# A change to a kernel

A Trainium2 kernel in Tile. Each change is traced through the code before it is run; then its result is given, and at the end why.

## The inputs

From the reference program:

~~~python
D_MODEL = 1024
BATCH = 1
SEQ = 512
DEPTH = 1
HEAD_DIM = 64
RET_HEADS = 8
NSA_HEADS = 8
NSA_KV_HEADS = 2
NSA_GROUP = NSA_HEADS // NSA_KV_HEADS
D_RET = RET_HEADS * HEAD_DIM
D_NSA = NSA_HEADS * HEAD_DIM
D_MIX = D_RET + D_NSA
D_KV = NSA_KV_HEADS * HEAD_DIM
N_BRANCH = 3
RET_CHUNK = 128
ROPE_THETA = 10000.0
CMP_BLOCK = 32
CMP_STRIDE = 16
CMP_HIDDEN = 256
SLC_BLOCK = 64
SLC_TOPK = 16
SLC_QBLOCK = 64
WIN_SIZE = 512
WIN_QBLOCK = 128
EPS = 1e-6
NEG = -1e30
FORCE_BONUS = 1e4
IN_WIDTHS = (D_RET, D_RET, D_RET, D_RET,
             D_NSA, D_NSA,
             D_KV, D_KV, D_KV, D_KV, D_KV, D_KV,
             N_BRANCH * NSA_HEADS)
D_IN = sum(IN_WIDTHS)
SPLIT_POINTS = [int(s) for s in np.cumsum(IN_WIDTHS)[:-1]]
kernel_name = "hymba_retnet_nsa_layer"
_first_inputs = setup_inputs
_narrow_inputs = setup_inputs
~~~

The reference program's inputs, by name, type and shape:

~~~text
x: float32 [1, 512, 1024]
norm_w: float32 [1, 1024]
w_in: float32 [1, 1024, 3864]
ret_norm_w: float32 [1, 8, 64]
q_norm_w: float32 [1, 64]
k_norm_cmp: float32 [1, 64]
k_norm_slc: float32 [1, 64]
k_norm_win: float32 [1, 64]
cmp_pos_k: float32 [1, 32, 64]
cmp_w1_k: float32 [1, 2048, 256]
cmp_w2_k: float32 [1, 256, 64]
cmp_pos_v: float32 [1, 32, 64]
cmp_w1_v: float32 [1, 2048, 256]
cmp_w2_v: float32 [1, 256, 64]
b_gate: float32 [1, 24]
w_out: float32 [1, 1024, 1024]
~~~

## The kernel

This version passes the check below.

~~~python
from contextlib import ExitStack
import numpy as np
import concourse.bass as bass
import concourse.tile as tile
from concourse import mybir
from concourse._compat import with_exitstack
F32 = mybir.dt.float32
F32R = mybir.dt.float32r
AF = mybir.ActivationFunctionType
ALU = mybir.AluOpType
AX = mybir.AxisListType
P = 128
T = 512
NT = 4
DM = 1024
KT = 8
HD = 64
EPS = 1e-6
NEG = -1e30
NCMP = 31
RQ, RK, RV, RG, NQ, NG, CK, SK, WK, GL = 0, 512, 1024, 1536, 2048, 2560, 3072, 3328, 3584, 3840
FILL_A = 1250.0
FILL_R0 = 2000.0
FILL_R1 = 2000.0
C_NEG = 0
C_CAU = C_NEG + 128
C_CMK = C_CAU + 128
C_ROWV = C_CMK + 128
C_BLK = C_ROWV + 4
C_FOLD = C_BLK + 4
C_COS = C_FOLD + 64
C_SIN = C_COS + 128
C_GQ = C_SIN + 256
C_GK = C_GQ + 32
C_END = C_GK + 32
R_QW, R_KC, R_KS, R_KW, R_BG = 0, 64, 128, 192, 256
R_END = 280
def shape_constants():
    c = np.zeros((P, C_END), np.float32)
    p = np.arange(P)
    c[:, C_NEG:C_NEG + 128] = np.where(p[None, :] <= p[:, None], 0.0, NEG)
    c[:, C_CAU:C_CAU + 128] = (p[None, :] >= p[:, None])
    n = np.arange(32)
    for i in range(NT):
        t = i * P + p
        ok = (16 * n[None, :] + 31 <= t[:, None]) & (n[None, :] < NCMP)
        c[:, C_CMK + 32 * i:C_CMK + 32 * i + 32] = np.where(ok, 0.0, NEG)
        c[:, C_ROWV + i] = t >= 31
    c[:, C_BLK:C_BLK + 4] = (p[:, None] // 32 == np.arange(4)[None, :])
    c[:, C_FOLD:C_FOLD + 64] = (p[:, None] % 64 == np.arange(64)[None, :])
    half = HD // 2
    ex = (np.arange(half, dtype=np.float32) / np.float32(half)).astype(np.float64)
    inv = (10000.0 ** (-ex)).astype(np.float32)
    t = np.arange(T, dtype=np.float32)
    ang = (t[:, None] * inv[None, :]).astype(np.float32).astype(np.float64)
    cos, sin = np.cos(ang), np.sin(ang)
    sin2 = np.concatenate([-sin, sin], 1)
    lg = np.log1p(-np.exp2(-5.0 - np.arange(8))).astype(np.float32).astype(np.float64)
    gq = np.exp(lg[None, :] * (np.arange(T) + 1.0)[:, None])
    gk = np.exp(-lg[None, :] * (np.arange(T) + 1.0)[:, None]) * HD ** -0.5
    for off, a in ((C_COS, cos), (C_SIN, sin2), (C_GQ, gq), (C_GK, gk)):
        w = a.shape[1]
        c[:, off:off + NT * w] = a.reshape(NT, P, w).transpose(1, 0, 2).reshape(P, NT * w)
    return c
@with_exitstack
def layer_kernel(ctx: ExitStack, tc: tile.TileContext, x, norm_w, w_in, w_out, ret_w, rowp, colp,
                 w1k, w2k, w1v, w2v, idc, cst, out):
    nc = tc.nc
    sb = ctx.enter_context(tc.tile_pool(name="sb", bufs=1))
    ps = ctx.enter_context(tc.tile_pool(name="ps", bufs=1, space=bass.MemoryType.PSUM))
    cnt = [0]
    SBB = {"B": 8, "P": 2, "raw": 2, "wh": 4, "wl": 4, "hlh": 3, "qn": 2, "sq": 3, "oS": 3, "kn": 2,
           "PTh": 2, "PTl": 2, "ss": 4, "rs": 4, "ss8": 3, "rs8": 3, "sm4": 3, "r4": 3, "mx4": 4}
    PSB = {"acc": 3, "S": 2, "T": 2, "O": 1}
    use = {}
    def S(shape, tag, dt=F32):
        use[tag] = max(use.get(tag, 0), int(np.prod(shape[1:])) * 4 * SBB.get(tag, 1))
        cnt[0] += 1
        return sb.tile(shape, dt, tag=tag, name=f"{tag}_{cnt[0]}", bufs=SBB.get(tag, 1))
    def PS(tag):
        cnt[0] += 1
        return ps.tile([P, 512], F32, tag="ps" + tag, name=f"ps{tag}_{cnt[0]}", bufs=PSB[tag])
    def mm(o, lhsT, rhs, start, stop):
        nc.tensor.matmul(o, lhsT, rhs, start=start, stop=stop)
    def f(ap):
        return ap.bitcast(F32)
    def bc(ap, d):
        return ap[:, :, None].to_broadcast([P, ap.shape[1], d])
    V, A, G = nc.vector, nc.scalar, nc.gpsimd
    units = []
    def add_units(src, c0, us, how):
        v = src.rearrange("(k p) c -> p k c", p=P)
        for a, u in enumerate(us):
            units.append((v[:, 4 * u:4 * u + 4, c0:c0 + 256], how[2 * a:2 * a + 2]))
    STREAM = [(w_in, CK, "PPVV"), (w_in, SK, "VPVP"), (w1k, 0, "VPVPVPVP"), (w_in, NQ, "VPVP"),
              (w1v, 0, "VPVPVPVP"), (w_in, WK, "VPVP"),
              (w_in, NG, "PPPP"), (w_in, NQ + 256, "PPVP"), (w_in, NG + 256, "PPPP"), (w_in, RK, "PVPV"),
              (w_in, RQ, "VVPV"), (w_in, RV, "PVPP"), (w_in, RG, "PPPP"), (w_in, RG + 256, "PPPP"),
              (w_in, RV + 256, "PPPP"), (w_in, RK + 256, "PVPV"), (w_in, RQ + 256, "VVPV")]
    for src, c0, how in STREAM:
        add_units(src, c0, range(len(how) // 2), how)
    for u in range(2):
        for c0 in range(0, DM, 256):
            add_units(w_out, c0, [u], "PV")
    raws = []
    ready = []
    pos = [0, 0]
    def load_unit():
        if pos[0] < len(units):
            raw = S([P, 4, 256], "raw")
            ap, how = units[pos[0]]
            nc.sync.dma_start(raw, ap)
            pos[0] += 1
            raws.append((raw, how))
    def prep_unit():
        if not raws:
            load_unit()
        raw, how = raws.pop(0)
        for a in range(2):
            wh = S([P, 2, 256], "wh", F32R)
            wl = S([P, 2, 256], "wl", F32R)
            r = raw[:, 2 * a:2 * a + 2]
            A.copy(wh, r)
            eng = V if how[a] == "V" else G
            eng.tensor_tensor(wl, r, f(wh), op=ALU.subtract)
            ready.append((wh, wl))
    def next_unit():
        while len(ready) < 3 and (raws or pos[0] < len(units)):
            prep_unit()
        return ready.pop(0)
    xr = x.rearrange("(t p) c -> t p c", p=P)
    xs = [S([P, 1024], "B") for _ in range(NT)]
    identt = S([P, P], "ident")
    nwr = S([1, 1024], "P")
    nc.sync.dma_start(xs[0], xr[0])
    nc.scalar.dma_start(identt, idc)
    nc.scalar.dma_start(nwr, norm_w)
    nc.sync.dma_start(xs[1], xr[1])
    load_unit()
    nc.sync.dma_start(xs[2], xr[2])
    nc.sync.dma_start(xs[3], xr[3])
    load_unit()
    cs = S([P, C_END], "cst")
    nc.sync.dma_start(cs, cst)
    ident = identt[:, :]
    fold = cs[:, C_FOLD:C_FOLD + 64]
    mhalf = S([P, 8], "mhalf")
    G.memset(mhalf, -0.5)
    ones = S([1, P], "ones")
    G.memset(ones, 1.0)
    nwp = [PS("S"), PS("S")]
    for b in range(2):
        mm(nwp[b], ones, nwr[:, 512 * b:512 * b + 512], True, True)
    hTh = S([P, KT, T], "hTh", F32R)
    hTl = S([P, KT, T], "hTl", F32R)
    identr = S([P, P], "identr", F32R)
    for i in range(NT):
        xt = xs[i]
        xn = S([P, 1024], "B")
        ss = S([P, 1], "ss")
        A.activation(xn, xt, AF.Square, accum_out=ss)
        rs = S([P, 1], "rs")
        V.tensor_scalar(ss, ss, 1.0 / DM, EPS, op0=ALU.mult, op1=ALU.add)
        G.tensor_tensor(rs, ss, mhalf[:, 0:1], op=ALU.pow)
        for b in range(2):
            V.scalar_tensor_tensor(xn[:, 512 * b:512 * b + 512], xt[:, 512 * b:512 * b + 512], rs, nwp[b],
                                   op0=ALU.mult, op1=ALU.mult)
        for b in range(2):
            tp = PS("T")
            for k in range(4):
                nc.tensor.transpose(tp[:, k * 128:k * 128 + 128], xn[:, (4 * b + k) * 128:(4 * b + k + 1) * 128], ident)
            tv = tp.rearrange("p (k t) -> p k t", k=4)
            dh = hTh[:, 4 * b:4 * b + 4, i * P:i * P + P]
            A.copy(dh, tv)
            V.tensor_tensor(hTl[:, 4 * b:4 * b + 4, i * P:i * P + P], tv, f(dh), op=ALU.subtract)
    V.tensor_copy(identr, ident)
    rowb = S([P, R_END], "rowb")
    nc.sync.dma_start(rowb, rowp[0:1, :].to_broadcast([P, R_END]))
    colb = S([P, 32], "colb")
    nc.sync.dma_start(colb, colp)
    w2t = S([P, 2, 2, 64], "w2t")
    nc.sync.dma_start(w2t[:, 0], w2k.rearrange("(k p) d -> p k d", p=P))
    nc.sync.dma_start(w2t[:, 1], w2v.rearrange("(k p) d -> p k d", p=P))
    kwq = S([P, 3, 64], "kwq")
    V.scalar_tensor_tensor(
        kwq, rowb[:, R_KC:R_KC + 192].rearrange("p (b d) -> p b d", b=3), 8.0,
        rowb[:, None, R_QW:R_QW + 64].to_broadcast([P, 3, 64]), op0=ALU.mult, op1=ALU.mult)
    def hh_(k):
        return hTh[:, k, :]
    def hl_(k):
        return hTl[:, k, :]
    def part(bank, b, ts, u, wh, wl, lh, ll, first, last):
        for kk in range(2):
            k = 2 * u + kk
            for t in ts:
                o = bank[:, t * 256:t * 256 + 256]
                lt = slice((2 * b + t) * P, (2 * b + t + 1) * P)
                mm(o, lh(k)[:, lt], wh[:, kk], first and kk == 0 and t == ts[0], False)
                mm(o, lh(k)[:, lt], wl[:, kk], False, False)
                mm(o, ll(k)[:, lt], wh[:, kk], False, last and kk == 1 and t == ts[-1])
    def proj(evac, lh=hh_, ll=hl_, us=(0, 1, 2, 3)):
        banks = [None, None]
        for u in us:
            w = next_unit()
            for b in range(2):
                if u == us[0]:
                    banks[b] = PS("acc")
                part(banks[b], b, (0, 1), u, *w, lh, ll, u == us[0], u == us[-1])
                if u == us[-1]:
                    evac(b, banks[b])
                yield 1280
    def proj_tile_major(evac):
        us = [next_unit() for _ in range(4)]
        for b in range(2):
            bank = PS("acc")
            for t in range(2):
                for u in range(4):
                    part(bank, b, (t,), u, *us[u], hh_, hl_, t == 0 and u == 0, t == 1 and u == 3)
            evac(b, bank)
            yield 5120
    def drain(g):
        for _ in g:
            pass
    fillers = []
    credit = [0.0]
    def fill(ns):
        credit[0] += ns
        while credit[0] > 0 and fillers:
            try:
                credit[0] -= next(fillers[0])
            except StopIteration:
                fillers.pop(0)
    def rms_scale(src, n):
        sq = S([P, 512], "sq")
        w = n * 64
        sv = sq[:, :w]
        if len(src.shape) == 4:
            sv = sv.rearrange("p (a n d) -> p a n d", a=src.shape[1], d=64)
        else:
            sv = sv.rearrange("p (n d) -> p n d", d=64)
        A.activation(sv, src, AF.Square)
        ss = S([P, 8], "ss8")
        V.reduce_sum(ss[:, :n], sq[:, :w].rearrange("p (n d) -> p n d", d=64), axis=AX.X)
        V.tensor_scalar(ss[:, :n], ss[:, :n], HD * EPS, None, op0=ALU.add)
        rs = S([P, 8], "rs8")
        G.tensor_tensor(rs[:, :n], ss[:, :n], mhalf[:, :n], op=ALU.pow)
        return rs[:, :n]
    def split_transpose_k(src, evac):
        n = src.shape[1]
        hlh = S([P, 4, 3, 64], "hlh", F32R)
        A.copy(hlh[:, :n, 0:3:2, :], src[:, :, None, :].to_broadcast([P, n, 2, 64]))
        G.tensor_tensor(hlh[:, :n, 1], src, f(hlh[:, :n, 0]), op=ALU.subtract)
        return hlh
    ckv = S([P, NT, 256], "yr")
    def ck_evac(b, bank):
        A.copy(ckv[:, 2 * b:2 * b + 2], bank.rearrange("p (t c) -> p t c", t=2))
    drain(proj_tile_major(ck_evac))
    kTg = [S([P, 2, 2, T], "B", F32R) for _ in range(2)]
    qTg = [S([P, 4, T], "B", F32R) for _ in range(2)]
    VHL = S([P, NT, 2, 2, 2, 64], "B", F32R)
    def kv_evac(br):
        def go(b, bank):
            v = bank.rearrange("p (t s g d) -> p t s g d", t=2, s=2, g=2)
            rs = rms_scale(v[:, :, 0], 4)
            kn = S([P, 4, 64], "kn")
            rsb = rs.rearrange("p (t g) -> p t g", t=2)[:, :, :, None].to_broadcast([P, 2, 2, 64])
            V.tensor_tensor(kn.rearrange("p (t g) d -> p t g d", t=2), v[:, :, 0], rsb, op=ALU.mult)
            dh = VHL[:, 2 * b:2 * b + 2, br, :, 0, :]
            A.copy(dh, v[:, :, 1])
            V.tensor_tensor(VHL[:, 2 * b:2 * b + 2, br, :, 1, :], v[:, :, 1], f(dh), op=ALU.subtract)
            G.tensor_tensor(kn, kn, kwq[:, None, 1 + br].to_broadcast([P, 4, 64]), op=ALU.mult)
            hlh = split_transpose_k(kn, None)
            for g in range(2):
                tp = PS("T")
                for t in range(2):
                    for s in range(2):
                        c = s * 256 + t * 128
                        nc.tensor.transpose(tp.bitcast(F32R)[:, c:c + 128], hlh[:, 2 * t + g, s:s + 2, :], identr)
                V.tensor_copy(kTg[g][:, br, :, 256 * b:256 * b + 256], tp.rearrange("p (s c) -> p s c", s=2))
        return go
    def q_split_transpose(src, dst, b):
        for t in range(2):
            hlh = S([P, 4, 3, 64], "hlh", F32R)
            s4 = src[:, 4 * t:4 * t + 4]
            A.copy(hlh[:, :, 0], s4)
            G.tensor_tensor(hlh[:, :, 1], s4, f(hlh[:, :, 0]), op=ALU.subtract)
            tp = PS("T")
            for h in range(4):
                nc.tensor.transpose(tp.bitcast(F32R)[:, h * 128:h * 128 + 128], hlh[:, h, 0:2, :], identr)
            A.copy(dst[:, :, (2 * b + t) * P:(2 * b + t + 1) * P], tp.rearrange("p (h c) -> p h c", h=4))
    def q_evac(g):
        def go(b, bank):
            v = bank.rearrange("p (n d) -> p n d", d=64)
            rs = rms_scale(v, 8)
            qn = S([P, 8, 64], "qn")
            V.tensor_tensor(qn, v, bc(rs, 64), op=ALU.mult)
            q_split_transpose(qn, qTg[g], b)
        return go
    kcT = S([P, 2, 64], "kcT", F32R)
    VCh = S([P, 2, 4, 64], "VCh", F32R)
    VCl = S([P, 2, 4, 64], "VCl", F32R)
    xbs = [None, None]
    def compress_in(kv):
        tp = PS("T")
        for t in range(NT):
            nc.tensor.transpose(tp[:, t * 128:t * 128 + 128], ckv[:, t, kv * 128:kv * 128 + 128], ident)
        kv2 = S([P, 2, 256], "sq")
        tv = tp.rearrange("p (m r) -> p r m", r=2)
        for g in range(2):
            for r in range(2):
                dst, src = kv2[r * 64:r * 64 + 64, g, :], tv[g * 64:g * 64 + 64, r, :]
                if r == 0:
                    A.copy(dst, src)
                else:
                    V.tensor_copy(dst, src)
        xbf = S([P, 16, 2, 32], "P")
        G.memset(xbf[:, :, :, 31:32], 0.0)
        for a in range(2):
            src = kv2.rearrange("p g (m b) -> p b g m", b=8)[:, :, :, a:a + 31]
            pe = colb[:, 16 * kv + 8 * a:16 * kv + 8 * a + 8][:, :, None, None].to_broadcast([P, 8, 2, 31])
            V.tensor_tensor(xbf[:, 8 * a:8 * a + 8, :, 0:31], src, pe, op=ALU.add)
        xb = S([P, 16, 2, 64], "B", F32R)
        xv = xbf.rearrange("p j g n -> p j (g n)")
        A.copy(xb[:, :, 0], xv)
        G.tensor_tensor(xb[:, :, 1], xv, f(xb[:, :, 0]), op=ALU.subtract)
        xbs[kv] = xb
    def compress(kv):
        xb = xbs[kv]
        hp = PS("acc")
        for u in range(8):
            wh, wl = next_unit()
            for kk in range(2):
                j = 2 * u + kk
                mm(hp[:, :256], xb[:, j], wh[:, kk], j == 0, False)
                mm(hp[:, :256], xb[:, j], wl[:, kk], False, j == 15)
        h1 = S([64, 3, 256], "hlh")
        A.copy(h1[:, 0], hp[64:128, :256])
        V.tensor_tensor(h1[:, 1], hp[0:64, :256], h1[:, 0], op=ALU.add)
        A.activation(h1[:, 0], h1[:, 1], AF.Tanh, scale=0.5)
        V.scalar_tensor_tensor(h1[:, 2], h1[:, 0], 1.0, h1[:, 1], op0=ALU.add, op1=ALU.mult)
        tp2 = PS("T")
        for k in range(2):
            nc.tensor.transpose(tp2[:, k * 64:k * 64 + 64], h1[:, 2, k * 128:k * 128 + 128], ident[:64, :64])
        if kv == 0:
            h1T = S([P, 2, 64], "h1T")
            A.activation(h1T, tp2[:, :128].rearrange("p (k n) -> p k n", k=2), AF.Copy, scale=0.5)
            kp = PS("T")
            for k in range(2):
                mm(kp[:64, :64], h1T[:, k], w2t[:, 0, k], k == 0, k == 1)
            sqc = S([64, 64], "sqc")
            ssc = S([64, 1], "ssc")
            A.activation(sqc, kp[:64, :64], AF.Square, accum_out=ssc)
            V.tensor_scalar(ssc, ssc, HD * EPS, None, op0=ALU.add)
            rsc = S([64, 1], "rsc")
            G.tensor_tensor(rsc, ssc, mhalf[:64, 0:1], op=ALU.pow)
            kcn = S([64, 64], "kcn")
            V.scalar_tensor_tensor(kcn, kp[:64, :64], rsc, kwq[:64, 0], op0=ALU.mult, op1=ALU.mult)
            kch = S([64, 3, 64], "kch", F32R)
            V.tensor_copy(kch[:, 0], kcn)
            V.tensor_copy(kch[:, 2], kcn)
            V.tensor_tensor(kch[:, 1], kcn, f(kch[:, 0]), op=ALU.subtract)
            tp3 = PS("T")
            for s in range(2):
                nc.tensor.transpose(tp3.bitcast(F32R)[:, s * 64:s * 64 + 64], kch[:, s:s + 2, :], identr[:64, :64])
            A.copy(kcT, tp3[:, :128].rearrange("p (s n) -> p s n", s=2))
        else:
            h1R = S([P, 4, 4, 32], "qn")
            A.activation(h1R, tp2[:, :128].rearrange("p (a n) -> p a n", a=4)[:, :, None, :]
                         .to_broadcast([P, 4, 4, 32]), AF.Copy, scale=0.5)
            vp = PS("T")
            for g in range(2):
                for k in range(2):
                    mm(vp[:, g * 64:g * 64 + 64], h1R[:, 2 * k + g], w2t[:, 1, k], k == 0, k == 1)
            vcf = S([P, 2, 4, 64], "qn")
            for g in range(2):
                V.tensor_tensor(
                    vcf[:, g], vp[:, None, g * 64:g * 64 + 64].to_broadcast([P, 4, 64]),
                    cs[:, C_BLK:C_BLK + 4, None].to_broadcast([P, 4, 64]), op=ALU.mult)
            A.copy(VCh, vcf)
            G.tensor_tensor(VCl, vcf, f(VCh), op=ALU.subtract)
    compress_in(0)
    compress_in(1)
    drain(proj(kv_evac(0)))
    compress(0)
    drain(proj(q_evac(0)))
    compress(1)
    drain(proj(kv_evac(1)))
    glr = S([P, KT, 24], "qn")
    nc.sync.dma_start(glr, w_in.rearrange("(k p) c -> p k c", p=P)[:, :, GL:GL + 24])
    glw = S([P, KT, 128], "B", F32R)
    G.memset(f(glw), 0.0)
    A.copy(glw[:, :, 0:24], glr)
    G.tensor_tensor(glw[:, :, 64:88], glr, f(glw[:, :, 0:24]), op=ALU.subtract)
    gps = PS("acc")
    for k in range(KT):
        mm(gps, glw[:, k], hTh[:, k], k == 0, False)
        mm(gps, glw[:, k], hTl[:, k], False, k == KT - 1)
    gsb = S([P, 512], "oS")
    A.copy(gsb, gps)
    gtp = PS("T")
    for t in range(NT):
        nc.tensor.transpose(gtp[:, t * 128:t * 128 + 128], gsb[:, t * 128:t * 128 + 128], ident)
    gv = gtp.rearrange("p (t c) -> p t c", t=NT)
    gate = S([P, NT, 24], "gate")
    V.tensor_tensor(gate, gv[:, :, 0:24], rowb[:, None, R_BG:R_BG + 24].to_broadcast([P, NT, 24]), op=ALU.add)
    V.tensor_tensor(gate, gv[:, :, 64:88], gate, op=ALU.add)
    A.activation(gate, gate, AF.Tanh, scale=0.5)
    V.tensor_scalar(gate, gate, 0.5, 0.5, op0=ALU.mult, op1=ALU.add)
    V.tensor_tensor(gate[:, :, 0:8], gate[:, :, 0:8],
                    cs[:, C_ROWV:C_ROWV + 4, None].to_broadcast([P, 4, 8]), op=ALU.mult)
    PcT = [None, None]
    def cmp_attention(g):
        sc = PS("S")
        for i in range(NT):
            for h in range(4):
                c = i * 128 + h * 32
                for s in range(2):
                    mm(sc[:, c:c + 32], qTg[g][:, h, i * P:i * P + P], kcT[:, s, g * 32:g * 32 + 32], s == 0, s == 1)
        yield 900
        pc = S([P, NT, 4, 32], "qn")
        pcf = pc.rearrange("p i h n -> p (i h) n")
        V.tensor_tensor(pc, sc.rearrange("p (i h n) -> p i h n", i=NT, h=4),
                        cs[:, C_CMK:C_CMK + 128].rearrange("p (i n) -> p i n", i=NT)[:, :, None, :]
                        .to_broadcast([P, NT, 4, 32]), op=ALU.add)
        mx = S([P, 16], "mxc")
        V.tensor_reduce(mx, pcf, axis=AX.X, op=ALU.max)
        G.tensor_tensor(pcf, pcf, bc(mx, 32), op=ALU.subtract)
        A.activation(pc, pc, AF.Exp)
        sm = S([P, 16], "smc")
        V.reduce_sum(sm, pcf, axis=AX.X)
        V.reciprocal(sm, sm)
        V.tensor_tensor(sm.rearrange("p (i h) -> p i h", i=NT), sm.rearrange("p (i h) -> p i h", i=NT),
                        gate[:, :, 4 * g:4 * g + 4], op=ALU.mult)
        G.tensor_tensor(pcf, pcf, bc(sm, 32), op=ALU.mult)
        tp = PS("T")
        for i in range(NT):
            nc.tensor.transpose(tp[:, i * P:i * P + P], pc[:, i], ident)
        pt = S([P, 2, 512], "PcT", F32R)
        A.copy(pt[:, 0], tp)
        V.tensor_tensor(pt[:, 1], tp, f(pt[:, 0]), op=ALU.subtract)
        PcT[g] = pt
        yield 430
    def silu2(bank, dst):
        th = S([P, 512], "sq")
        A.activation(th, bank, AF.Tanh, scale=0.5)
        V.scalar_tensor_tensor(dst, th.rearrange("p (t c) -> p t c", t=2), 1.0,
                               bank.rearrange("p (t c) -> p t c", t=2), op0=ALU.add, op1=ALU.mult)
    yn = S([P, NT, 512], "yn")
    def ng_evac(hf):
        def go(b, bank):
            silu2(bank, yn[:, 2 * b:2 * b + 2, 256 * hf:256 * hf + 256])
        return go
    rkT, rqT, rV = {}, {}, {}
    yr = []
    def rope(bank, b, hf, goff):
        v = bank.rearrange("p (t h d) -> p t h d", t=2, h=4)
        xg = S([P, 2, 4, 64], "qn")
        gt = cs[:, goff:goff + 32].rearrange("p (t h) -> p t h", t=4)[:, 2 * b:2 * b + 2, 4 * hf:4 * hf + 4]
        V.tensor_tensor(xg, v, gt[:, :, :, None].to_broadcast([P, 2, 4, 64]), op=ALU.mult)
        co = cs[:, C_COS:C_COS + 128].rearrange("p (t d) -> p t d", t=4)[:, 2 * b:2 * b + 2]
        si = cs[:, C_SIN:C_SIN + 256].rearrange("p (t d) -> p t d", t=4)[:, 2 * b:2 * b + 2]
        t1 = S([P, 2, 4, 64], "sq")
        t2 = S([P, 2, 4, 64], "sq")
        for t in range(2):
            G.tensor_tensor(t1[:, t].rearrange("p h (r d) -> p (h r) d", r=2),
                            xg[:, t].rearrange("p h (r d) -> p (h r) d", r=2),
                            co[:, t, None, :].to_broadcast([P, 8, 32]), op=ALU.mult)
        G.tensor_tensor(t2[:, :, :, 0:32], xg[:, :, :, 32:64],
                        si[:, :, None, 0:32].to_broadcast([P, 2, 4, 32]), op=ALU.mult)
        G.tensor_tensor(t2[:, :, :, 32:64], xg[:, :, :, 0:32],
                        si[:, :, None, 32:64].to_broadcast([P, 2, 4, 32]), op=ALU.mult)
        G.tensor_tensor(xg, t1, t2, op=ALU.add)
        return xg.rearrange("p t h d -> p (t h) d")
    def rk_evac(hf):
        def go(b, bank):
            if b == 0:
                rkT[hf] = [S([P, 2, 2, T], "B", F32R) for _ in range(2)]
            kr = rope(bank, b, hf, C_GK)
            hl = [split_transpose_k(kr[:, 4 * t:4 * t + 4], None) for t in range(2)]
            for h in range(4):
                tp = PS("T")
                for t in range(2):
                    for s in range(2):
                        c = s * 256 + t * 128
                        nc.tensor.transpose(tp.bitcast(F32R)[:, c:c + 128], hl[t][:, h, s:s + 2, :], identr)
                dst = rkT[hf][h // 2][:, h % 2, :, 256 * b:256 * b + 256]
                if h % 2:
                    A.copy(dst, tp.rearrange("p (s c) -> p s c", s=2))
                else:
                    V.tensor_copy(dst, tp.rearrange("p (s c) -> p s c", s=2))
        return go
    def rq_evac(hf):
        def go(b, bank):
            if b == 0:
                rqT[hf] = S([P, 4, T], "B", F32R)
            q_split_transpose(rope(bank, b, hf, C_GQ), rqT[hf], b)
        return go
    def rv_evac(hf):
        def go(b, bank):
            if b == 0:
                rV[hf] = S([P, NT, 4, 2, 64], "B", F32R)
            v = bank.rearrange("p (t h d) -> p t h d", t=2, h=4)
            for t in range(2):
                dh = rV[hf][:, 2 * b + t, :, 0, :]
                A.copy(dh, v[:, t])
                V.tensor_tensor(rV[hf][:, 2 * b + t, :, 1, :], v[:, t], f(dh), op=ALU.subtract)
        return go
    rwt = {}
    def rg_evac(hf):
        def go(b, bank):
            if not yr:
                yr.append(S([P, NT, 512], "yr"))
            if b == 0:
                rwt[hf] = S([P, 256], "rw")
                nc.sync.dma_start(rwt[hf], ret_w[0:1, 256 * hf:256 * hf + 256].to_broadcast([P, 256]))
            dst = yr[0][:, 2 * b:2 * b + 2, 256 * hf:256 * hf + 256]
            silu2(bank, dst)
            G.tensor_tensor(dst, dst, rwt[hf][:, None, :].to_broadcast([P, 2, 256]), op=ALU.mult)
        return go
    state = {}
    def stage_a(g, i, br):
        qs = slice(i * P, i * P + P)
        w = (i + 1) * P
        nh = 4 if i == 0 else 2 if i == 1 else 1
        pt = S([P, 4, w], "P")
        sm = S([P, 4], "sm4")
        state[g, i, br] = (pt, sm)
        for h0 in range(0, 4, nh):
            sp = PS("S")
            for a in range(nh):
                for s in range(2):
                    mm(sp[:, a * w:a * w + w], qTg[g][:, h0 + a, qs], kTg[g][:, br, s, :w], s == 0, s == 1)
            sv = sp[:, :nh * w].rearrange("p (a w) -> p a w", a=nh)
            dg = sv[:, :, w - P:w]
            V.tensor_tensor(dg, dg, cs[:, None, C_NEG:C_NEG + P].to_broadcast([P, nh, P]), op=ALU.add)
            mx = S([P, 4], "mx4")
            V.tensor_reduce(mx[:, :nh], sv, axis=AX.X, op=ALU.max, negate=True)
            for a in range(nh):
                A.activation(pt[:, h0 + a], sv[:, a], AF.Exp, bias=mx[:, a:a + 1], accum_out=sm[:, h0 + a:h0 + a + 1])
            yield 1.0 * nh * w / 512
    def stage_b(g, i, br):
        pt, sm = state.pop((g, i, br))
        r = S([P, 4], "r4")
        V.reciprocal(r, sm)
        V.tensor_tensor(r, r, gate[:, i, 8 + 8 * br + 4 * g:12 + 8 * br + 4 * g], op=ALU.mult)
        for h in range(4):
            V.tensor_scalar(pt[:, h], pt[:, h], r[:, h:h + 1], None, op0=ALU.mult)
        if br == 0:
            state["po"] = PS("O")
        po = state["po"]
        for j in range(i + 1):
            tp = PS("T")
            for h in range(4):
                nc.tensor.transpose(tp[:, h * 128:h * 128 + 128], pt[:, h, j * P:j * P + P], ident)
            ph = S([P, 512], "PTh", F32R)
            pl = S([P, 512], "PTl", F32R)
            A.copy(ph, tp)
            V.tensor_tensor(pl, tp, f(ph), op=ALU.subtract)
            lv = VHL[:, j, br, g]
            mm(po, lv, ph, br == 0 and j == 0, False)
            mm(po, lv, pl, False, br == 1 and j == i)
            yield 1.0
        if br == 1:
            oS = S([P, 512], "oS")
            A.copy(oS, po)
            pend.append((g, i, oS))
    pend = []
    def fin_tile():
        g, i, oS = pend.pop(0)
        fin = PS("T")
        vch, vcl = VCh[:, g], VCl[:, g]
        pch, pcl = PcT[g][:, 0, i * P:i * P + P], PcT[g][:, 1, i * P:i * P + P]
        mm(fin[:, :256], pch, vch, True, False)
        mm(fin[:, :256], pch, vcl, False, False)
        mm(fin[:, :256], pcl, vch, False, False)
        for h in range(4):
            mm(fin[:, h * 64:h * 64 + 64], oS[:, h * P:h * P + P], fold, False, h == 3)
        yv = yn[:, i, g * 256:g * 256 + 256]
        V.scalar_tensor_tensor(yv, fin[:, :256], 0.5, yv, op0=ALU.mult, op1=ALU.mult)
    marks = set()
    def mark(m):
        marks.add(m)
        return
        yield
    fillers += [cmp_attention(0), proj(ng_evac(0)), mark("g0"),
                proj(q_evac(1)), proj(ng_evac(1)), proj(rk_evac(0)), proj(rq_evac(0)), mark("f0")]
    later = [cmp_attention(1), mark("g1"), proj(rv_evac(0)), proj(rg_evac(0)), proj(rg_evac(1)), proj(rv_evac(1))]
    FA = FILL_A
    prev = None
    for g in range(2):
        if g == 1:
            fillers += later
        for i in range(NT):
            for br in range(2):
                sa = stage_a(g, i, br)
                sb_ = stage_b(*prev) if prev else iter(())
                done = 0
                while done < 2:
                    done = 0
                    for st in (sa, sb_):
                        c = next(st, None)
                        if c is None:
                            done += 1
                        else:
                            fill(FA * c)
                while pend and f"g{pend[0][0]}" in marks:
                    fin_tile()
                prev = (g, i, br)
    for c in stage_b(*prev):
        fill(FA * c)
    while fillers:
        fill(1e9)
    credit[0] = 0.0
    while pend:
        fin_tile()
    def y_transpose(src, dh, dl, kts):
        n = len(kts)
        m = 4 // n
        for t0 in range(0, NT, m):
            tp = PS("T")
            for a, k in enumerate(kts):
                for t in range(m):
                    c = (a * m + t) * 128
                    nc.tensor.transpose(tp[:, c:c + 128], src[:, t0 + t, k * 128:k * 128 + 128], ident)
            tv = tp.rearrange("p (k c) -> p k c", k=n)
            d1 = dh[:, kts[0]:kts[0] + n, t0 * P:(t0 + m) * P]
            A.copy(d1, tv)
            V.tensor_tensor(dl[:, kts[0]:kts[0] + n, t0 * P:(t0 + m) * P], tv, f(d1), op=ALU.subtract)
    ynh = S([P, 4, T], "P", F32R)
    ynl = S([P, 4, T], "P", F32R)
    y_transpose(yn, ynh, ynl, [0, 1, 2, 3])
    yrt = []
    def ret_pair(hf, hp):
        fin = PS("T")
        for hh in range(2):
            h = 2 * hp + hh
            po = PS("O")
            for j in range(NT):
                n = T - j * P
                sp = PS("S")
                for s in range(2):
                    mm(sp[:, :n], rkT[hf][hp][:, hh, s, j * P:j * P + P], rqT[hf][:, h, j * P:], s == 0, s == 1)
                V.tensor_tensor(sp[:, :P], sp[:, :P], cs[:, C_CAU:C_CAU + P], op=ALU.mult)
                ph = S([P, 512], "PTh", F32R)
                pl = S([P, 512], "PTl", F32R)
                A.copy(ph[:, :n], sp[:, :n])
                V.tensor_tensor(pl[:, :n], sp[:, :n], f(ph[:, :n]), op=ALU.subtract)
                mm(po[:, j * P:], rV[hf][:, j, h], ph[:, :n], j == 0, False)
                mm(po[:, j * P:], rV[hf][:, j, h], pl[:, :n], False, j == NT - 1)
                yield n / 512
            oS = S([P, 512], "oS")
            A.copy(oS, po)
            for t in range(NT):
                c = hh * 256 + t * 64
                mm(fin[:, c:c + 64], oS[:, t * P:t * P + P], fold, True, True)
        fv = fin.rearrange("p (n d) -> p n d", d=64)
        rs = rms_scale(fv, 8)
        on = S([P, 8, 64], "qn")
        V.tensor_tensor(on, fv, bc(rs, 64), op=ALU.mult)
        for hh in range(2):
            c = 256 * hf + 128 * hp + 64 * hh
            V.scalar_tensor_tensor(yr[0][:, :, c:c + 64], on[:, 4 * hh:4 * hh + 4], 4.0, yr[0][:, :, c:c + 64],
                                   op0=ALU.mult, op1=ALU.mult)
    xo = x.rearrange("(t p) c -> p t c", p=P)
    oo = out.rearrange("(t p) c -> p t c", p=P)
    part_sb = []
    def out1_evac(c):
        def go(b, bank):
            if not part_sb:
                part_sb.extend(S([P, 2, 1024], "B") for _ in range(2))
            dst = part_sb[b][:, :, 256 * c:256 * c + 256]
            nc.sync.dma_start(dst, xo[:, 2 * b:2 * b + 2, 256 * c:256 * c + 256])
            V.tensor_tensor(dst, bank.rearrange("p (t c) -> p t c", t=2), dst, op=ALU.add)
        return go
    def out2_evac(c):
        def go(b, bank):
            dst = part_sb[b][:, :, 256 * c:256 * c + 256]
            V.tensor_tensor(dst, bank.rearrange("p (t c) -> p t c", t=2), dst, op=ALU.add)
            nc.sync.dma_start(oo[:, 2 * b:2 * b + 2, 256 * c:256 * c + 256], dst)
        return go
    fillers += [proj(rk_evac(1)), proj(rq_evac(1))]
    for hp in range(2):
        for c in ret_pair(0, hp):
            fill(FILL_R0 * c)
    while fillers:
        fill(1e9)
    credit[0] = 0.0
    for c in range(4):
        fillers.append(proj(out1_evac(c), lambda k: ynh[:, k], lambda k: ynl[:, k], (0, 1)))
    yrh = yrl = None
    for hp in range(2):
        for c in ret_pair(1, hp):
            fill(FILL_R1 * c)
        if hp == 0:
            yrh = S([P, 4, T], "B", F32R)
            yrl = S([P, 4, T], "B", F32R)
            y_transpose(yr[0], yrh, yrl, [0, 1])
        y_transpose(yr[0], yrh, yrl, [2 + hp])
    while fillers:
        fill(1e9)
    for c in range(4):
        drain(proj(out2_evac(c), lambda k: yrh[:, k - 4], lambda k: yrl[:, k - 4], (2, 3)))
    print("SBUF", sum(use.values()) / 1024, {k: v / 1024 for k, v in use.items() if v >= 512})
def kernel(x, norm_w, w_in, ret_norm_w, q_norm_w, k_norm_cmp, k_norm_slc, k_norm_win,
           cmp_pos_k, cmp_w1_k, cmp_w2_k, cmp_pos_v, cmp_w1_v, cmp_w2_v, b_gate, w_out):
    import concourse.bacc as _bacc
    from concourse.bass_utils import run_bass_kernel_spmd as _run
    a = lambda v: np.ascontiguousarray(np.asarray(v))
    wo = a(w_out)[0].reshape(2, 512, DM)
    pos = [a(v)[0].reshape(16, 128).T for v in (cmp_pos_k, cmp_pos_v)]
    arrays = {
        "x": a(x)[0],
        "norm_w": a(norm_w).reshape(1, DM),
        "w_in": a(w_in)[0],
        "w_out": np.ascontiguousarray(np.concatenate([wo[1], wo[0]], 0)),
        "ret_w": a(ret_norm_w).reshape(1, 512),
        "rowp": np.concatenate([a(v).reshape(1, -1) for v in
                                (q_norm_w, k_norm_cmp, k_norm_slc, k_norm_win, b_gate)], 1),
        "colp": np.ascontiguousarray(np.concatenate(pos, 1)),
        "w1k": a(cmp_w1_k)[0], "w2k": a(cmp_w2_k)[0],
        "w1v": a(cmp_w1_v)[0], "w2v": a(cmp_w2_v)[0],
        "idc": np.eye(P, dtype=np.float32),
        "cst": shape_constants(),
    }
    nc = _bacc.Bacc("TRN2", target_bir_lowering=False, num_devices=1)
    args = [nc.dram_tensor(n, v.shape, mybir.dt.from_np(v.dtype), kind="ExternalInput").ap()
            for n, v in arrays.items()]
    args.append(nc.dram_tensor("out", (T, DM), F32, kind="ExternalOutput").ap())
    with tile.TileContext(nc, schedule_with_timeline_sim=True) as tc:
        layer_kernel(tc, *args)
    r = _run(nc, [arrays], core_ids=[0])
    return r.results[0]["out"].reshape(1, T, DM)
~~~

## The check

Each version is built for the chip and then run in the instruction-level simulator with its race detector on. The run must end, and the outputs must be finite and agree with the reference within bounds. A version can fail by a data race, a semaphore race, a deadlock, NaN or inf, wrong values, a read of memory that it has not written, or a refusal by the build. The simulator fills memory that was never written with NaN and refuses most reads of bytes that still belong to an earlier tile. Tile gives a tile its slot at its first write; tiles of one tag take their slots in the order in which the code first writes them, while other ready work may be reordered; a deadlock over slots is found when the kernel is built. The race detector takes semaphore waits and drains, with what follows from them, as order. Queue order serves between TensorE's matmuls and transposes, except in the row-tile case below; on another engine it does not order a compute instruction's write after an earlier compute instruction's read, whatever the distance. It also counts as data races, when nothing orders them, two engines on one PSUM bank and 32-partition quadrant, reads included; two matmuls from different row tiles of one tiling mode into one bank and quadrant; and two Pool instructions in which different Q7 cores both read or both write the same 16 partitions, the cores being counted from each operand's start partition. A wait on an engine's compute instruction covers its earlier compute instructions. Most reads of SBUF or PSUM bytes last written under another tensor's name are refused, padding included.

## Change 1, to the kernel above

~~~diff
--- before.py
+++ after.py
@@ -19,9 +19,9 @@
 NEG = -1e30
 NCMP = 31
 RQ, RK, RV, RG, NQ, NG, CK, SK, WK, GL = 0, 512, 1024, 1536, 2048, 2560, 3072, 3328, 3584, 3840
-FILL_A = 1250.0
-FILL_R0 = 2000.0
-FILL_R1 = 2000.0
+FILL_A = (1400.0, 1000.0)
+FILL_R = 500.0
+FILL_R1 = 500.0
 C_NEG = 0
 C_CAU = C_NEG + 128
 C_CMK = C_CAU + 128
@@ -69,8 +69,8 @@
     sb = ctx.enter_context(tc.tile_pool(name="sb", bufs=1))
     ps = ctx.enter_context(tc.tile_pool(name="ps", bufs=1, space=bass.MemoryType.PSUM))
     cnt = [0]
-    SBB = {"B": 8, "P": 2, "raw": 2, "wh": 4, "wl": 4, "hlh": 3, "qn": 2, "sq": 3, "oS": 3, "kn": 2,
-           "PTh": 2, "PTl": 2, "ss": 4, "rs": 4, "ss8": 3, "rs8": 3, "sm4": 3, "r4": 3, "mx4": 4}
+    SBB = {"B": 8, "P": 2, "raw": 2, "wh": 4, "wl": 4, "hlh": 3, "qn": 2, "sq": 3, "oS": 2, "kn": 2,
+           "PTh": 2, "PTl": 2, "on": 1, "ss": 4, "rs": 4, "ss8": 3, "rs8": 3, "sm4": 3, "r4": 3, "mx4": 4}
     PSB = {"acc": 3, "S": 2, "T": 2, "O": 1}
     use = {}
     def S(shape, tag, dt=F32):
@@ -92,13 +92,18 @@
         v = src.rearrange("(k p) c -> p k c", p=P)
         for a, u in enumerate(us):
             units.append((v[:, 4 * u:4 * u + 4, c0:c0 + 256], how[2 * a:2 * a + 2]))
-    STREAM = [(w_in, CK, "PPVV"), (w_in, SK, "VPVP"), (w1k, 0, "VPVPVPVP"), (w_in, NQ, "VPVP"),
-              (w1v, 0, "VPVPVPVP"), (w_in, WK, "VPVP"),
-              (w_in, NG, "PPPP"), (w_in, NQ + 256, "PPVP"), (w_in, NG + 256, "PPPP"), (w_in, RK, "PVPV"),
-              (w_in, RQ, "VVPV"), (w_in, RV, "PVPP"), (w_in, RG, "PPPP"), (w_in, RG + 256, "PPPP"),
-              (w_in, RV + 256, "PPPP"), (w_in, RK + 256, "PVPV"), (w_in, RQ + 256, "VVPV")]
-    for src, c0, how in STREAM:
-        add_units(src, c0, range(len(how) // 2), how)
+    def add_pair(sa, sb_):
+        for u in range(2):
+            for (src, c0, u0, how) in (sa, sb_):
+                add_units(src, c0, [u0 + u], how[2 * u:2 * u + 2])
+    add_units(w_in, CK, (0, 1), "PPVV")
+    add_pair((w_in, SK, 0, "VPVP"), (w1k, 0, 0, "VVVV"))
+    add_pair((w_in, NQ, 0, "VPVP"), (w1k, 0, 2, "VVVV"))
+    add_pair((w_in, WK, 0, "VPVP"), (w1v, 0, 0, "VVVV"))
+    add_pair((w_in, NG, 0, "PPPP"), (w1v, 0, 2, "VPVP"))
+    for c0, how in ((NQ + 256, "PPVP"), (NG + 256, "PPPP"), (RK, "PVVP"), (RQ, "VVVP"), (RV, "PVPP"),
+                    (RG, "PPPP"), (RG + 256, "PPPP"), (RV + 256, "PPPP"), (RK + 256, "VVVP"), (RQ + 256, "VVVP")):
+        add_units(w_in, c0, (0, 1), how)
     for u in range(2):
         for c0 in range(0, DM, 256):
             add_units(w_out, c0, [u], "PV")
@@ -326,13 +331,14 @@
         xbs[kv] = xb
     def compress(kv):
         xb = xbs[kv]
-        hp = PS("acc")
+        hp = PS("SO"[kv])
         for u in range(8):
             wh, wl = next_unit()
             for kk in range(2):
                 j = 2 * u + kk
                 mm(hp[:, :256], xb[:, j], wh[:, kk], j == 0, False)
                 mm(hp[:, :256], xb[:, j], wl[:, kk], False, j == 15)
+            yield 430
         h1 = S([64, 3, 256], "hlh")
         A.copy(h1[:, 0], hp[64:128, :256])
         V.tensor_tensor(h1[:, 1], hp[0:64, :256], h1[:, 0], op=ALU.add)
@@ -378,19 +384,32 @@
                     cs[:, C_BLK:C_BLK + 4, None].to_broadcast([P, 4, 64]), op=ALU.mult)
             A.copy(VCh, vcf)
             G.tensor_tensor(VCl, vcf, f(VCh), op=ALU.subtract)
-    compress_in(0)
-    compress_in(1)
-    drain(proj(kv_evac(0)))
-    compress(0)
-    drain(proj(q_evac(0)))
-    compress(1)
-    drain(proj(kv_evac(1)))
     glr = S([P, KT, 24], "qn")
     nc.sync.dma_start(glr, w_in.rearrange("(k p) c -> p k c", p=P)[:, :, GL:GL + 24])
     glw = S([P, KT, 128], "B", F32R)
     G.memset(f(glw), 0.0)
     A.copy(glw[:, :, 0:24], glr)
     G.tensor_tensor(glw[:, :, 64:88], glr, f(glw[:, :, 0:24]), op=ALU.subtract)
+    def inter(pa, pb):
+        live = True
+        while live:
+            live = False
+            for gen, n in ((pa, 4), (pb, 2)):
+                for _ in range(n):
+                    v = next(gen, None)
+                    if v is not None:
+                        live = True
+                        yield v
+    def take(gen, n):
+        for _ in range(n):
+            v = next(gen, None)
+            if v is None:
+                return
+            yield v
+    cgen = [compress(0), compress(1)]
+    compress_in(0)
+    compress_in(1)
+    drain(inter(proj(kv_evac(0)), take(cgen[0], 4)))
     gps = PS("acc")
     for k in range(KT):
         mm(gps, glw[:, k], hTh[:, k], k == 0, False)
@@ -408,6 +427,8 @@
     V.tensor_scalar(gate, gate, 0.5, 0.5, op0=ALU.mult, op1=ALU.add)
     V.tensor_tensor(gate[:, :, 0:8], gate[:, :, 0:8],
                     cs[:, C_ROWV:C_ROWV + 4, None].to_broadcast([P, 4, 8]), op=ALU.mult)
+    drain(inter(proj(q_evac(0)), cgen[0]))
+    drain(inter(proj(kv_evac(1)), take(cgen[1], 4)))
     PcT = [None, None]
     def cmp_attention(g):
         sc = PS("S")
@@ -577,42 +598,6 @@
             mm(fin[:, h * 64:h * 64 + 64], oS[:, h * P:h * P + P], fold, False, h == 3)
         yv = yn[:, i, g * 256:g * 256 + 256]
         V.scalar_tensor_tensor(yv, fin[:, :256], 0.5, yv, op0=ALU.mult, op1=ALU.mult)
-    marks = set()
-    def mark(m):
-        marks.add(m)
-        return
-        yield
-    fillers += [cmp_attention(0), proj(ng_evac(0)), mark("g0"),
-                proj(q_evac(1)), proj(ng_evac(1)), proj(rk_evac(0)), proj(rq_evac(0)), mark("f0")]
-    later = [cmp_attention(1), mark("g1"), proj(rv_evac(0)), proj(rg_evac(0)), proj(rg_evac(1)), proj(rv_evac(1))]
-    FA = FILL_A
-    prev = None
-    for g in range(2):
-        if g == 1:
-            fillers += later
-        for i in range(NT):
-            for br in range(2):
-                sa = stage_a(g, i, br)
-                sb_ = stage_b(*prev) if prev else iter(())
-                done = 0
-                while done < 2:
-                    done = 0
-                    for st in (sa, sb_):
-                        c = next(st, None)
-                        if c is None:
-                            done += 1
-                        else:
-                            fill(FA * c)
-                while pend and f"g{pend[0][0]}" in marks:
-                    fin_tile()
-                prev = (g, i, br)
-    for c in stage_b(*prev):
-        fill(FA * c)
-    while fillers:
-        fill(1e9)
-    credit[0] = 0.0
-    while pend:
-        fin_tile()
     def y_transpose(src, dh, dl, kts):
         n = len(kts)
         m = 4 // n
@@ -626,12 +611,10 @@
             d1 = dh[:, kts[0]:kts[0] + n, t0 * P:(t0 + m) * P]
             A.copy(d1, tv)
             V.tensor_tensor(dl[:, kts[0]:kts[0] + n, t0 * P:(t0 + m) * P], tv, f(d1), op=ALU.subtract)
-    ynh = S([P, 4, T], "P", F32R)
-    ynl = S([P, 4, T], "P", F32R)
-    y_transpose(yn, ynh, ynl, [0, 1, 2, 3])
     yrt = []
     def ret_pair(hf, hp):
-        fin = PS("T")
+        on = S([P, 8, 64], "on")
+        sq = S([P, 512], "sq")
         for hh in range(2):
             h = 2 * hp + hh
             po = PS("O")
@@ -650,17 +633,72 @@
                 yield n / 512
             oS = S([P, 512], "oS")
             A.copy(oS, po)
+            fin = PS("T")
             for t in range(NT):
-                c = hh * 256 + t * 64
-                mm(fin[:, c:c + 64], oS[:, t * P:t * P + P], fold, True, True)
-        fv = fin.rearrange("p (n d) -> p n d", d=64)
-        rs = rms_scale(fv, 8)
-        on = S([P, 8, 64], "qn")
-        V.tensor_tensor(on, fv, bc(rs, 64), op=ALU.mult)
+                mm(fin[:, t * 64:t * 64 + 64], oS[:, t * P:t * P + P], fold, True, True)
+            fv = fin[:, :256].rearrange("p (n d) -> p n d", d=64)
+            A.activation(sq[:, hh * 256:hh * 256 + 256], fin[:, :256], AF.Square)
+            V.tensor_copy(on[:, 4 * hh:4 * hh + 4], fv)
+            yield 0.1
+        ss = S([P, 8], "ss8")
+        V.reduce_sum(ss, sq.rearrange("p (n d) -> p n d", d=64), axis=AX.X)
+        V.tensor_scalar(ss, ss, HD * EPS, None, op0=ALU.add)
+        rs = S([P, 8], "rs8")
+        G.tensor_tensor(rs, ss, mhalf, op=ALU.pow)
+        V.tensor_tensor(on, on, bc(rs, 64), op=ALU.mult)
         for hh in range(2):
             c = 256 * hf + 128 * hp + 64 * hh
             V.scalar_tensor_tensor(yr[0][:, :, c:c + 64], on[:, 4 * hh:4 * hh + 4], 4.0, yr[0][:, :, c:c + 64],
                                    op0=ALU.mult, op1=ALU.mult)
+    marks = set()
+    def mark(m):
+        marks.add(m)
+        return
+        yield
+    fillers += [inter(proj(ng_evac(0)), cgen[1]), cmp_attention(0), mark("g0"),
+                proj(q_evac(1)), proj(ng_evac(1)), proj(rk_evac(0)), proj(rq_evac(0)), mark("f0")]
+    later = [cmp_attention(1), mark("g1"), proj(rv_evac(0)), mark("r0"), proj(rg_evac(0)), proj(rg_evac(1)),
+             proj(rv_evac(1)), mark("q1"), proj(rk_evac(1)), proj(rq_evac(1))]
+    def ret0():
+        for hp in range(2):
+            yield from ret_pair(0, hp)
+    r0 = ret0()
+    prev = None
+    for g in range(2):
+        if g == 1:
+            fillers += later
+        for i in range(NT):
+            for br in range(2):
+                sa = stage_a(g, i, br)
+                sb_ = stage_b(*prev) if prev else iter(())
+                done = 0
+                while done < 2:
+                    done = 0
+                    for st in (sa, sb_):
+                        c = next(st, None)
+                        if c is None:
+                            done += 1
+                        else:
+                            fill(FILL_A[g] * c)
+                while pend and f"g{pend[0][0]}" in marks:
+                    fin_tile()
+                prev = (g, i, br)
+                if "r0" in marks and br == 0:
+                    for _ in range(5):
+                        if next(r0, None) is not None:
+                            fill(FILL_R)
+    for c in stage_b(*prev):
+        fill(FILL_A[1] * c)
+    for c in r0:
+        fill(FILL_R * c)
+    while fillers:
+        fill(1e9)
+    credit[0] = 0.0
+    while pend:
+        fin_tile()
+    ynh = S([P, 4, T], "P", F32R)
+    ynl = S([P, 4, T], "P", F32R)
+    y_transpose(yn, ynh, ynl, [0, 1, 2, 3])
     xo = x.rearrange("(t p) c -> p t c", p=P)
     oo = out.rearrange("(t p) c -> p t c", p=P)
     part_sb = []
@@ -678,13 +716,6 @@
             V.tensor_tensor(dst, bank.rearrange("p (t c) -> p t c", t=2), dst, op=ALU.add)
             nc.sync.dma_start(oo[:, 2 * b:2 * b + 2, 256 * c:256 * c + 256], dst)
         return go
-    fillers += [proj(rk_evac(1)), proj(rq_evac(1))]
-    for hp in range(2):
-        for c in ret_pair(0, hp):
-            fill(FILL_R0 * c)
-    while fillers:
-        fill(1e9)
-    credit[0] = 0.0
     for c in range(4):
         fillers.append(proj(out1_evac(c), lambda k: ynh[:, k], lambda k: ynl[:, k], (0, 1)))
     yrh = yrl = None
~~~

### Trace

1. Diff by hunk.
   - Fill rates: `FILL_A` becomes a pair, `FILL_R`/`FILL_R1` are 500.
   - Tags: `oS` 3→2, new `on` with 1 slot.
   - Weight stream: reordered by `add_pair`, new V/P letters.
   - `compress` becomes a generator; its bank moves from `acc` to `S` (kv 0) or `O` (kv 1).
   - `glw` is built before `compress_in`; `inter`, `take`, `cgen` are new.
   - Attention loop moves below `ret_pair`; `ret0` is interleaved after `br == 0`.
   - `ret_pair`: `fin` per head, with `on` and `sq` held across yields.
   - `ynh`/`ynl` and the half-1 `rk`/`rq` projections move.

2. Does each consumer get its own weights? A raw unit feeds two `next_unit` calls. `inter` takes 4 yields of `proj` (two u, both b) and then 2 of `compress` (two u). That is one raw unit each, as `add_pair` lays down: SK0, w1k0, SK1, w1k1; NQ0, w1k2, NQ1, w1k3; WK with w1v 0,1; NG with w1v 2,3. `take(...,4)` stops without a fifth step. After that NQ+256, NG+256, RK, RQ, RV, RG, RG+256, RV+256, RK+256, RQ+256 matches the filler order q1, ng1, rk0, rq0, rv0, rg0, rg1, rv1, rk1, rq1. The order holds.

3. Does `compress` run to its end, and is `xb` set? The body starts at the first `next`, after both `compress_in` calls. In the third `inter` round `proj` is exhausted and the next step runs the tail. So kv 0 ends within the q0 drain, and kv 1 in the first filler.

4. Slot `O` (one): four units of `hp` for kv 1 are written before attention, and the rest lie in the filler. Could `po` deadlock against it? The filler costs 8·1280 + 4·430 = 11960. Yields granted at 1400: (0,0,0) 1, (0,0,1) 3, (0,1,0) 6, (0,1,1) 7, 8, 9. The tail is traced at 9 (12600).
   - Before it in code are `stage_b(0,0,0)`, `stage_b(0,0,1)` and j=0 of `stage_b(0,1,0)`. Their `po` matmuls wait for `hp`.
   - Held meanwhile: both `PTh`/`PTl` slots and one `T` bank, whose copy waits for a third `PTh`.
   - Releasing `hp` needs the remaining `wh`/`wl`, then `h1` of tag `hlh`, then `A.copy(h1[:, 0], hp[64:128, :256])` and the V add. Neither `T` nor `PTh` is among them.
   - The ng work in between needs `acc`, `sq`, `yn`, all free. Ready work may pass the waiting matmul, so `hp` drains. The cycle does not close.

5. `oS` with two slots: entries wait in `pend` for `g0`. Filler plus `cmp_attention(0)` is 13290; 14000 is granted by the end of (0,1,1), so `g0` is set there. By then only (0,0) is pending, and `fin_tile` follows at once. Two slots are enough.

6. `PcT` has one slot. By the end of g=0, 36·1400 = 50400 is granted, while rq0 ends at 54250. In (1,0,0) the last yield of `stage_b(0,3,1)` brings 55400, past 55150, so `A.copy(pt[:, 0], tp)` of g=1 is traced before `fin_tile` of (0,3), which reads `PcT[0]`. Does this lock? The copy waits and holds one `T` bank. The `fin` bank takes the other, since no further `T` tile lies between. It needs `oS`, `VCh` and the old `PcT`, none of them waiting on the new one. `fin` completes and the slot frees.

7. `B` (eight). First writes: glw, xb0, xb1, VHL, kTg×2, qTg0, qTg1 make 8. Freeing glw and both xb admits rkT0×2 and rqT0, 8 again. rV0 and rV1 take the slots of kTg0 and qTg0, whose last readers are traced in g=0. Can rkT1 come too early and tie up `T`? Thresholds: rv0 ends 65820, rg0 76060, rg1 86300, rv1 96540, and the first rk1 evacuation needs more than 104220. Grants: (1,2,0) 69400 + 2500, (1,2,1) 77900, (1,3,0) 84900 + 2500, (1,3,1) 95400, the last `stage_b` 99400, the remaining r0 2600 more, 102000. So rk1 evacuates in the `while fillers` right after r0, after kTg1, qTg1 and VHL have had their last readers traced. Safe by about 2200.

8. Interleaved `ret_pair` and `O`: at `br == 0` the previous pair's `A.copy(oS, po)` has been traced. Five steps are four j plus `yield 0.1`, so a whole head including its own `A.copy(oS, po)`. The next `po` comes at `stage_b(...,0)`. No accumulation is open across another.

9. Inputs of `ret_pair(0, ·)`: `mark("r0")` follows rv0, and rk0, rq0 precede it. `yr[0]` is touched only in the pair's tail, the eleventh step, after `stage_b(1,3,1)` at 99400, when rg0 (76060) has written its columns. For half 1, rg1 is complete. No early read.

10. `on` and `sq` across yields: `sq[:, hh * 256:...]` and `on[:, 4 * hh:...]` fill all 512 columns over two heads before the reduce. `sq` holds one of three; silu2 needs one more, and rope needs two. The second pair's `on` is first written after the first pair's tail. `fin[:, :256]` is written by four whole single matmuls with `start` True; nothing accumulates, so clearing bits does no harm. By the Trainium skill's PSUM page two engines on one bank and quadrant collide even when both read: the Square on ScalarE and the V copy do read one bank, but both are ordinary tile accesses for which Tile inserts same-bank waits. The result matches the old formula: sum of squares + HD·EPS, power -0.5, factor 4.0.

11. Space: `oS` gives back 2 KiB and `on` takes 2 KiB. PSUM stays at 3+2+2+1 = 8 banks. New operands: G pow reads only SBUF (`ss`, `mhalf`), and `hp`, `fin` are read by A and V. This is legal for GPSIMD, which has no PSUM port.

12. Tail: `ynh`/`ynl` take `P` after the last `pt`. `B` holds rkT1×2, rqT1, rV1, part0, yrh, yrl, part1, eight in all, after the half-0 tiles are dead. `pend` is emptied before `y_transpose(yn, ...)`.

13. Weighing: no step ends in a fault. The riskiest access is `po` on the single `O` bank while `hp` of kv 1 is half accumulated. It is closed by `h1 = S([64, 3, 256], "hlh")` and the two reads of `hp`, which need nothing the blocked work holds. The `PcT` overlap is next, and `fin` still finds a `T` bank there. A pass is expected; what doubt remains is over slot order.

Verdict before the run: it passes the check (chance of passing: 80 in 100).

### Result

The version passed the check.

## Why change 1 passed

A near version deadlocked:

~~~text
DeadlockException: Deadlock detected!
Tile psO_573_2968 (needed by I-2978, InstMatmult from kernel.py::84) is waiting for a slot of tag 'psO' of pool 'ps' (bufs=1); all of that tag's slots are held by psO_568_2950.
Tile PTh_597_3075 (needed by I-3077, InstTensorCopy from kernel.py::629) is waiting for a slot of tag 'PTh' of pool 'sb' (bufs=2); all of that tag's slots are held by PTh_575_2974, PTh_591_3046.
Tile psS_618_3171 (needed by I-3172, InstMatmult from kernel.py::84) is waiting for a slot of tag 'psS' of pool 'ps' (bufs=2); all of that tag's slots are held by psS_596_3071, psS_614_3148.
[cut]
~~~

From that version to this one:

~~~diff
--- before.py
+++ after.py
@@ -681,10 +681,11 @@
                         else:
                             fill(FILL_A[g] * c)
-                            if "r0" in marks and br == 1:
-                                if next(r0, None) is not None:
-                                    fill(FILL_R)
                 while pend and f"g{pend[0][0]}" in marks:
                     fin_tile()
                 prev = (g, i, br)
+                if "r0" in marks and br == 0:
+                    for _ in range(5):
+                        if next(r0, None) is not None:
+                            fill(FILL_R)
     for c in stage_b(*prev):
         fill(FILL_A[1] * c)
~~~

Tag `psO` has one slot; besides `hp` of `compress(1)`, which is finished before `r0` starts, two accumulations use it. `stage_b` opens `po` at `if br == 0:` and closes it with `A.copy(oS, po)` at `if br == 1:`; `ret_pair` opens its own per head.

The near version stepped `r0` inside the loop whenever `br == 1`, so one head's `po` and the attention `po` were open together. Its message shows `psO_573` waiting on `psO_568`. It does not name owners. The numbering makes it likely that `psO_568` is the head's, and that `PTh_575` and `PTh_591` belong to `stage_b`, whose matmuls wait for `psO_573`. `psS_596` next to `PTh_597` fits `ret_pair`, which then cannot get a `PTh` slot, so it never finishes the matmuls that would release `psO_568`.

This version steps after the loop at `if "r0" in marks and br == 0:`. There `stage_b(*prev)` was a `br == 1` stage and has copied its `po` out, and the next `po` opens only in the next iteration. `for _ in range(5)` is exactly one head: four `yield n / 512` and one `yield 0.1`, with `A.copy(oS, po)` between. The eleventh step runs the pair's tail and the next head's first j, so alignment holds. The deciding rule, first writes in code order within limited slots, is the check's.

On a chip. No chip run of this version is shown, and a pass in the simulator leaves that open.

The trace in hindsight. The forecast was right. Step 8 decided it: previous copy traced, five steps a whole head, next `po` only in `stage_b(...,0)`. Recounted, these hold: 11960 and 13290 for the first fillers, 50400, 55400, 69400, 95400, 99400 and 102000 for the grants, 104220 for the first rk1 evacuation. The build settles the slot doubts of steps 4, 6 and 7 for this schedule. Step 13 ranked the `hp`/`po` overlap above step 8's interleave, which the near run shows was where it breaks.

To carry over. When a generator that holds a single-slot accumulator is stepped inside another loop using that tag, count its yields and check that each group of steps starts and ends with no accumulator of either user open, or that the open one can be finished with nothing the blocked work holds.
